# Hybrid layer: windowed attention and an mLSTM branch, gated and merged

A Trainium2 kernel in Tile, and a series of changes to it. Each change is traced through the code, then its result is given.

Phase one runs over two halves of eight 128-row blocks. For each half it normalises the input into float32r high and low parts in `units`, then walks `PLAN`, where `load_w` streams each weight section and TensorE multiplies it into `pj` banks. Sections marked A feed `attn_block`, sections marked M feed `mlstm_block`, and sections marked F produce the convolved `qT` and `kT`, the gates, or both. The branch results and gates go to DRAM tiles `att_d`, `hm_d` and `gate_d`. Phase two reads them back, applies gates and output projections, and writes `out`; data dependencies on tiles and the slots of each tag order all engines.

## The inputs

The reference program's inputs, by name, type and shape:

~~~text
x: float32 [1, 2048, 1024]
meta_tokens: float32 [16, 1024]
norm_pre: float32 [1, 1024]
w_in: float32 [1, 1024, 8712]
attn_sinks: float32 [1, 16]
conv_w: float32 [1, 4, 1024]
conv_b: float32 [1, 1024]
mlstm_gate_bias: float32 [1, 8]
mlstm_head_norm: float32 [1, 1024]
w_attn_out: float32 [1, 1024, 1024]
w_mlstm_out: float32 [1, 1024, 1024]
w_out: float32 [1, 1024, 1024]
norm_post: float32 [1, 1024]
~~~

## The kernel

This version passes the check below.

~~~python
from contextlib import ExitStack
import numpy as np
import concourse.bass as bass
import concourse.tile as tile
from concourse import mybir
from concourse._compat import with_exitstack
F32 = mybir.dt.float32
R = mybir.dt.float32r
BF = mybir.dt.bfloat16
I32 = mybir.dt.int32
AF = mybir.ActivationFunctionType
ALU = mybir.AluOpType
PSUM = bass.MemoryType.PSUM
DRAM = bass.MemoryType.DRAM
D = 1024
SEQ = 2048
NM = 16
KT = D // 128
NB = SEQ // 128
SB = 512
NH = 16
NG = 4
HD = 64
MH = 4
MV = 256
EPS = 1e-6
HALF_BLOCKS = 8
NHALF = NB // HALF_BLOCKS
SBH = HALF_BLOCKS * 128 // SB
BIG = 1e30
C_Q, C_K, C_V, C_AZ, C_MQK, C_MV, C_I, C_F, C_O, C_MZ, C_GA, C_GM = (
    0, 1024, 1280, 1536, 2560, 3584, 4608, 4612, 4616, 5640, 6664, 7688)
def _r(a, n):
    return list(range(a, a + n))
def _plan():
    plan = []
    ft = {}
    for n, base in (("az", C_AZ), ("mz", C_MZ), ("ga", C_GA), ("gm", C_GM)):
        for i in range(8):
            ft[(n, i)] = _r(base + 128 * i, 128)
    for h in range(MH):
        ft[("q", h)] = _r(C_MQK + 128 * h, 128)
        ft[("k", h)] = _r(C_MQK + 512 + 128 * h, 128)
    def fblock(tiles):
        plan.append(("F", tiles, sum((ft[t] for t in tiles), [])))
    def tg(g):
        cols = _r(C_Q + 256 * g, 256) + _r(C_K + 64 * g, 64) + _r(C_V + 64 * g, 64)
        if g == 0:
            cols += _r(C_I, 8)
        plan.append(("A", g, cols))
    def th(h):
        plan.append(("M", h, _r(C_MV + MV * h, MV) + _r(C_O + MV * h, MV)))
    for i in range(4):
        tg(i)
        fblock([("q", i), ("k", i), ("ga", i), ("ga", i + 4)])
        th(i)
        if i < 3:
            fblock([("az", 2 * i), ("az", 2 * i + 1), ("mz", 2 * i), ("mz", 2 * i + 1)])
    fblock([("az", 6), ("az", 7), ("mz", 6), ("mz", 7)])
    fblock([("gm", i) for i in range(4)])
    fblock([("gm", i) for i in range(4, 8)])
    return plan
PLAN = _plan()
@with_exitstack
def hybrid_layer(ctx: ExitStack, tc: tile.TileContext, x, xT, mx, mxT, gpre, w_all, w2, negs, cw, cb,
                 gbias, hnorm, gpost, rope, ident, sel, bmask, out):
    nc = tc.nc
    V, S, G, T = nc.vector, nc.scalar, nc.gpsimd, nc.tensor
    tt, stt, ts = V.tensor_tensor, V.scalar_tensor_tensor, V.tensor_scalar
    def pool(name, bufs=1, space=None, es=ctx):
        kw = {} if space is None else {"space": space}
        return es.enter_context(tc.tile_pool(name=name, bufs=bufs, **kw))
    const = pool("const")
    dram = pool("dram", 1, DRAM)
    units = pool("units", 16)
    wp = pool("wp", 9)
    stage = pool("stage", 5)
    ps_p = pool("ps_p", 2, PSUM)
    ps_s = pool("ps_s", 2, PSUM)
    ps_t = pool("ps_t", 2, PSUM)
    ps_a = pool("ps_a", 2, PSUM)
    def ctile(name, shape, dt=F32):
        return const.tile(shape, dt, name=name)
    def cload(name, src, shape, dt=F32):
        t = ctile(name, shape, dt)
        nc.sync.dma_start(out=t, in_=src)
        return t
    def f(t):
        return t.bitcast(F32)
    ident_t = cload("ident", ident, [128, 128])
    gpre_t = cload("gpre", gpre, [128, KT])
    sink_t = cload("sinks", negs.partition_broadcast(128), [128, NH])
    negs_t = ctile("negs", [128, NH])
    ts(negs_t, sink_t, -1.0, None, ALU.mult)
    cw_t = cload("cw", cw, [128, KT, 4])
    cb_t = cload("cb", cb, [128, KT])
    gb_t = cload("gb", gbias.partition_broadcast(128), [128, 8])
    hn_t = cload("hn", hnorm, [128, KT])
    rope_t = cload("rope", rope, [128, NB + 1, 32])
    sel_t = cload("sel", sel, [NM, 128])
    bm_t = cload("bm", bmask, [128, 4])
    ones_t = ctile("ones", [128, 128])
    G.memset(ones_t, 1.0)
    um_t = ctile("um", [128, 128])
    G.affine_select(um_t, ones_t, pattern=[[1, 128]], compare_op=ALU.is_gt, fill=0.0, base=0, channel_multiplier=-1)
    um_t = um_t.bitcast(I32)
    big_t = ctile("big", [128, 1])
    G.memset(big_t, BIG)
    mh_t = ctile("mhalf", [128, HALF_BLOCKS + 1])
    G.memset(mh_t, -0.5)
    att_d = dram.tile([KT, 128, SEQ], F32, name="att_d")
    hm_d = dram.tile([KT, 128, SEQ], F32, name="hm_d")
    gate_d = {n: dram.tile([KT, 128, SEQ], F32, name=f"{n}_d") for n in ("az", "mz", "ga", "gm")}
    def load_w(src, off, w):
        his, los = [], []
        pri = tc.high_priority()
        pri.__enter__()
        for k in range(KT):
            raw = wp.tile([128, SB], F32, name="wraw", bufs=3)
            nc.sync.dma_start(out=raw[:, :w],
                              in_=src[off + k * 128 * w:off + (k + 1) * 128 * w].rearrange("(p n) -> p n", n=w))
            hi = wp.tile([128, SB], R, name="whi")
            S.copy(hi[:, :w], raw[:, :w])
            lo = wp.tile([128, SB], R, name="wlo")
            tt(lo[:, :w], raw[:, :w], f(hi)[:, :w], ALU.subtract)
            his.append(hi)
            los.append(lo)
        pri.__exit__(None, None, None)
        return his, los
    def rsqrt_mean(ssq, out_rs, n, p=128):
        G.tensor_scalar(ssq, ssq, 1.0 / D, n, ALU.mult, ALU.add)
        G.tensor_tensor(out_rs, ssq, mh_t[:p, :ssq.shape[1]], ALU.pow)
    KM = [ctile(f"km{g}", [128, 2, NM], R) for g in range(NG)]
    VM = [ctile(f"vm{g}", [128, 128], R) for g in range(NG)]
    C_st = [ctile(f"cst{h}", [128, MV + 1]) for h in range(MH)]
    halo = [ctile(f"halo{i}", [128, 3]) for i in range(2 * MH)]
    kcar = [ctile(f"kcar{g}", [128, 2, 128], R) for g in range(NG)]
    vcar = [ctile(f"vcar{g}", [128, 2, HD], R) for g in range(NG)]
    mcar = ctile("mcar", [1, MH])
    V.memset(mcar, 0.0)
    um = ctile("umeta", [128, KT, 80], R)
    G.memset(f(um), 0.0)
    with ExitStack() as es1:
        wk = pool("wk", 2, None, es1)
        def wt(name, shape, dt=F32, bufs=None):
            kw = {} if bufs is None else {"bufs": bufs}
            return wk.tile(shape, dt, name=name, **kw)
        mss = wt("mss", [128, 2], bufs=1)
        for i in range(2):
            xs = stage.tile([128, SB], F32, name="xs")
            nc.sync.dma_start(out=xs[:NM], in_=mx[:, i * SB:(i + 1) * SB])
            S.activation(xs[:NM], xs[:NM], AF.Square, accum_out=mss[:NM, i:i + 1])
        mrs = wt("mrs", [128, 2], bufs=1)
        tt(mrs[:NM, 0:1], mss[:NM, 0:1], mss[:NM, 1:2], ALU.add)
        rsqrt_mean(mrs[:NM, 0:1], mrs[:NM, 1:2], EPS, NM)
        mps = ps_p.tile([128, SB], F32, name="pj")
        T.transpose(out=mps[:, :NM], in_=mrs[:NM, 1:2].broadcast_to([NM, 128]), identity=ident_t[:NM, :NM])
        mu_ = wt("mu", [128, KT, NM], bufs=1)
        nc.sync.dma_start(out=mu_, in_=mxT)
        for k in range(KT):
            stt(mu_[:, k], mu_[:, k], gpre_t[:, k:k + 1], mps[:, :NM], ALU.mult, ALU.mult)
        S.copy(um[:, :, 0:NM], mu_)
        tt(um[:, :, 64:64 + NM], mu_, f(um)[:, :, 0:NM], ALU.subtract)
        def meta_proj(wh, wl, c0, n, dst):
            ps = ps_p.tile([128, SB], F32, name="pj")
            i = 0
            for k in range(KT):
                for w in (wh[k], wl[k]):
                    T.matmul(ps[0:80, :n], lhsT=um[:, k, :], rhs=w[:, c0:c0 + n],
                             start=(i == 0), stop=(i == 2 * KT - 1))
                    i += 1
            tmp = stage.tile([128, SB], F32, name="xs")
            S.copy(tmp[:NM, :n], ps[64:64 + NM, :n])
            tt(dst, ps[0:NM, :n], tmp[:NM, :n], ALU.add)
        def apply_rope(view, pos, nh, p):
            c = rope_t[:p, pos:pos + 1, 0:16].broadcast_to([p, nh, 16])
            sn = rope_t[:p, pos:pos + 1, 16:24].broadcast_to([p, nh, 8])
            sp = rope_t[:p, pos:pos + 1, 24:32].broadcast_to([p, nh, 8])
            a = wt("ropa", [128, 6, 16])
            b = wt("ropb", [128, 6, 16])
            G.tensor_tensor(a[:p, :nh], view[:, :, 0:16], c, ALU.mult)
            G.tensor_tensor(b[:p, :nh, 0:8], view[:, :, 8:16], sn, ALU.mult)
            G.tensor_tensor(b[:p, :nh, 8:16], view[:, :, 0:8], sp, ALU.mult)
            G.tensor_tensor(view[:, :, 0:16], a[:p, :nh], b[:p, :nh], ALU.add)
        GTs = [None] * NHALF
        def gates(c, gt_raw, nb):
            n = nb * 4
            bi = gb_t[:, 0:4].rearrange("p (a h) -> p a h", a=1).broadcast_to([128, nb, 4])
            bf_ = gb_t[:, 4:8].rearrange("p (a h) -> p a h", a=1).broadcast_to([128, nb, 4])
            def gtile(nm):
                return wt(nm, [128, 36], bufs=1)[:, :n]
            def v3(t):
                return t.rearrange("p (a h) -> p a h", h=4)
            li, ff, e, d, w, w2_, p_ = (gtile(x) for x in ("g_li", "g_f", "g_e", "g_d", "g_w", "g_w2", "g_p"))
            tt(v3(li), gt_raw[:, :nb, 0:4], bi, ALU.add)
            tt(v3(ff), gt_raw[:, :nb, 4:8], bf_, ALU.add)
            ts(e, ff, -1.0, None, ALU.mult)
            tt(e, e, ff, ALU.min)
            S.activation(e, e, AF.Exp)
            ts(d, e, 2.0, None, ALU.add)
            V.reciprocal(d, d)
            tt(w, e, d, ALU.mult)
            tt(w2_, w, w, ALU.mult)
            ts(p_, w2_, 1.0 / 17.0, None, ALU.mult)
            for m in (15, 13, 11, 9, 7, 5, 3):
                stt(p_, p_, 1.0 / m, w2_, ALU.add, ALU.mult)
            stt(p_, p_, 1.0, w, ALU.add, ALU.mult)
            ts(ff, ff, 0.0, None, ALU.min)
            stt(ff, p_, -2.0, ff, ALU.mult, ALU.add)
            tr = ps_t.tile([128, SB], F32, name="tr")
            T.transpose(out=tr[:n, 0:128], in_=li, identity=ident_t)
            T.transpose(out=tr[:n, 128:256], in_=ff, identity=ident_t)
            sc = stage.tile([128, SB], F32, name="xs")
            lr = sc[:n, 0:256]
            V.tensor_copy(lr, tr[:n, 0:256])
            X = stage.tile([128, SB], F32, name="xs").rearrange("p (a t) -> p a t", a=4)[:n]
            b = sc[:n, 256:384]
            V.tensor_tensor_scan(b, ones_t[:n], lr[:, 128:256], 0.0, ALU.mult, ALU.add)
            tt(X[:, 0], lr[:, 0:128], b, ALU.subtract)
            cm = sc[:n, 384:512]
            V.tensor_tensor_scan(cm, X[:, 0], X[:, 0], -3.0e38, ALU.max, ALU.max)
            t2 = ps_t.tile([128, SB], F32, name="tr")
            T.transpose(out=t2[0:1, 0:n], in_=b[:, 127:128], identity=ident_t[:n, :n])
            T.transpose(out=t2[0:1, 64:64 + n], in_=cm[:, 127:128], identity=ident_t[:n, :n])
            rl = wt("g_rl", [1, 2, 64], bufs=1)
            V.tensor_copy(rl[:, :, :n], t2[0:1, 0:128].rearrange("p (a n) -> p a n", a=2)[:, :, :n])
            mr = wt("g_mr", [1, 40], bufs=1)
            V.tensor_copy(mr[:, 0:4], mcar)
            for h in range(MH):
                V.tensor_tensor_scan(mr[:, 4 + h:4 + n:4], rl[:, 1, h:n:4], rl[:, 0, h:n:4], mr[:, h:h + 1],
                                     ALU.max, ALU.add)
            V.tensor_copy(mcar, mr[:, n:n + 4])
            T.transpose(out=t2[:n, 128:129], in_=mr[:, 0:n], identity=ident_t[0:1, 0:1])
            m0 = wt("g_m0", [36, 4], bufs=1)[:n]
            V.tensor_copy(m0[:, 0:1], t2[:n, 128:129])
            ts(X[:, 1], cm, m0[:, 0:1], None, ALU.max)
            ml = X[:, 1, 127:128]
            ts(m0[:, 1:2], ml, -1.0, None, ALU.mult)
            S.activation(m0[:, 2:3], ml, AF.Exp, bias=m0[:, 0:1], scale=-1.0)
            tt(X[:, 2], b, X[:, 1], ALU.add)
            S.activation(X[:, 2], X[:, 2], AF.Exp, scale=-1.0)
            ts(X[:, 2], X[:, 2], float(4.0 * np.sqrt(128.0)), None, ALU.mult)
            S.activation(X[:, 3], X[:, 0], AF.Exp, bias=m0[:, 1:2])
            t3 = ps_t.tile([128, SB], F32, name="tr")
            for i in range(4):
                T.transpose(out=t3[:, i * 36:i * 36 + n], in_=X[:, i], identity=ident_t[:n, :n])
            T.transpose(out=t3[:, 144:144 + n], in_=m0[:, 2:3].broadcast_to([n, 128]), identity=ident_t[:n, :n])
            T.transpose(out=t3[:, 180:180 + n], in_=m0[:, 0:1].broadcast_to([n, 128]), identity=ident_t[:n, :n])
            GT = wt("GT", [128, 6, 36], bufs=1)
            V.tensor_copy(GT[:, :, :n], t3[:, 0:216].rearrange("p (a n) -> p a n", a=6)[:, :, :n])
            GTs[c] = GT
        vring = [None]
        kring = [None]
        def attn_meta(g, wh, wl, gt_raw):
            n = 136 if g == 0 else 128
            kv = stage.tile([128, SB], F32, name="xs")[:NM, 0:200]
            meta_proj(wh, wl, 256, n, kv[:, 64:64 + n])
            if g == 0:
                V.tensor_copy(gt_raw[0:NM, 0, :], kv[:, 192:200])
            V.tensor_copy(kv[:, 0:64], kv[:, 64:128])
            apply_rope(kv[:, 0:128].rearrange("p (a d) -> p a d", a=2), NB, 2, NM)
            tr = ps_t.tile([128, SB], F32, name="tr")
            T.transpose(out=tr[:, 0:NM], in_=kv[:, 0:128], identity=ident_t[:NM, :NM])
            T.matmul(tr[:, 64:128], lhsT=sel_t, rhs=kv[:, 128:192], start=True, stop=True)
            S.copy(KM[g][:, 0], tr[:, 0:NM])
            tt(KM[g][:, 1], tr[:, 0:NM], f(KM[g])[:, 0], ALU.subtract)
            S.copy(VM[g][:, 0:64], tr[:, 64:128])
            tt(VM[g][:, 64:128], tr[:, 64:128], f(VM[g])[:, 0:64], ALU.subtract)
        def attn_block(g, b, ps):
            qkv = wt("qkv", [128, 384], bufs=8)
            S.copy(qkv[:, 0:320], ps[:, 0:320])
            S.copy(qkv[:, 320:384], ps[:, 256:320])
            apply_rope(qkv.rearrange("p (h d) -> p h d", d=64), b, 6, 128)
            last = b % HALF_BLOCKS == HALF_BLOCKS - 1
            vt = vcar[g] if last and b < NB - 1 else wt("vt", [128, 2, HD], R, bufs=8)
            vp = vcar[g] if b % HALF_BLOCKS == 0 else vring[0]
            vring[0] = vt
            S.copy(vt[:, 0], ps[:, 320:384])
            tt(vt[:, 1], ps[:, 320:384], f(vt)[:, 0], ALU.subtract)
            tr = ps_t.tile([128, SB], F32, name="tr")
            for i in range(3):
                T.transpose(out=tr[:, 128 * i:128 * i + 128], in_=qkv[:, 128 * i:128 * i + 128], identity=ident_t)
            qs = wt("qs", [128, 2, 2, 128], R)
            tq = tr[:, 0:256].rearrange("p (a t) -> p a t", a=2)
            S.activation(qs[0:64, :, 0, :], tq[0:64], AF.Copy, scale=-0.125)
            S.activation(qs[64:128, :, 1, :], tq[64:128], AF.Copy, scale=-0.125)
            stt(qs[64:128, :, 0, :], tq[0:64], -0.125, f(qs)[0:64, :, 0, :], ALU.mult, ALU.subtract)
            stt(qs[0:64, :, 1, :], tq[64:128], -0.125, f(qs)[64:128, :, 1, :], ALU.mult, ALU.subtract)
            ks = wt("ks", [128, 2, 272], R)
            S.copy(ks[:, 0, 144:272], tr[:, 256:384])
            tt(ks[:, 1, 144:272], tr[:, 256:384], f(ks)[:, 0, 144:272], ALU.subtract)
            G.tensor_copy(ks[:, :, 128:144], f(KM[g]))
            if b > 0:
                src = f(kcar[g]) if b % HALF_BLOCKS == 0 else f(kring[0])[:, :, 144:272]
                V.tensor_copy(ks[:, :, 0:128], src)
            if last and b < NB - 1:
                V.tensor_copy(kcar[g], f(ks)[:, :, 144:272])
            kring[0] = ks
            P = wt("P", [128, 4, 144])
            mn = wt("mn", [128, 16])
            c0 = 0 if b > 0 else 128
            for h in range(4):
                s = (h % 2) * 2 + h // 2
                sp = ps_s.tile([128, SB], F32, name="s")
                for i in range(2):
                    T.matmul(sp[:, c0:272], lhsT=qs[:, h // 2, h % 2, :], rhs=ks[:, i, c0:272],
                             start=(i == 0), stop=(i == 1))
                V.copy_predicated(sp[:, 144:272], um_t, sp[:, 0:128] if b > 0 else big_t.broadcast_to([128, 128]))
                jk = wt("junk", [128, 144], BF)
                ts(jk, sp[:, 128:272], negs_t[:, 4 * g + h:4 * g + h + 1], None, ALU.min, ALU.min,
                   accum_out=mn[:, s:s + 1])
                S.activation(P[:, s], sp[:, 128:272], AF.Exp, bias=mn[:, s:s + 1], scale=-1.0,
                             accum_out=mn[:, 4 + s:5 + s])
            nsv = negs_t[:, 4 * g:4 * g + 4].rearrange("p (pr pa) -> p pa pr", pa=2)
            tt(mn[:, 8:12].rearrange("p (pa pr) -> p pa pr", pa=2), mn[:, 0:4].rearrange("p (pa pr) -> p pa pr", pa=2),
               nsv, ALU.subtract)
            S.activation(mn[:, 8:12], mn[:, 8:12], AF.Exp)
            tt(mn[:, 4:8], mn[:, 4:8], mn[:, 8:12], ALU.add)
            V.reciprocal(mn[:, 12:16], mn[:, 4:8])
            rv = mn[:, 12:16].rearrange("p (s a) -> p s a", a=1)
            Pm = wt("Pm", [128, 4, NM])
            tt(Pm, P[:, :, 0:NM], rv.broadcast_to([128, 4, NM]), ALU.mult)
            tt(P[:, :, NM:], P[:, :, NM:], rv.broadcast_to([128, 4, 128]), ALU.mult)
            tp = ps_t.tile([128, SB], F32, name="tr")
            for s in range(4):
                T.transpose(out=tp[:, 128 * s:128 * s + 128], in_=P[:, s, 16:144], identity=ident_t)
            tm = ps_t.tile([128, SB], F32, name="tr")
            T.transpose(out=tm[0:64, 0:128], in_=Pm.rearrange("p s j -> p (s j)"), identity=ident_t)
            pc = wt("pc", [128, 2, 4, 128], R, bufs=1)
            tpv = tp.rearrange("p (s q) -> p s q", s=4)
            S.copy(pc[:, 0], tpv)
            tt(pc[:, 1], tpv, f(pc)[:, 0], ALU.subtract)
            if b > 0:
                pp = wt("pp", [128, 2, 4, 128], R, bufs=1)
                for i in range(2):
                    G.affine_select(pp[:, i], f(pc)[:, i], pattern=[[0, 4], [-1, 128]], compare_op=ALU.is_gt,
                                    fill=0.0, base=0, channel_multiplier=1)
            for i in range(2):
                G.affine_select(pc[:, i], f(pc)[:, i], pattern=[[0, 4], [1, 128]], compare_op=ALU.is_ge,
                                fill=0.0, base=0, channel_multiplier=-1)
            pm = wt("pm", [128, 128], R, bufs=1)
            S.copy(pm[0:64], tm[0:64, 0:128])
            tt(pm[64:128], tm[0:64, 0:128], f(pm)[0:64], ALU.subtract)
            pmb = wt("pmb", [128, 4, 128], R, bufs=1)
            G.tensor_tensor(pmb, f(pm).rearrange("p (a q) -> p a q", a=1).broadcast_to([128, 4, 128]),
                            bm_t.rearrange("p (s a) -> p s a", a=1).broadcast_to([128, 4, 128]), ALU.mult)
            acc = ps_a.tile([128, SB], F32, name="acc")
            ops = [(VM[g], pmb), (vt.rearrange("p a d -> p (a d)"), pc[:, 0]),
                   (vt.rearrange("p a d -> p (a d)"), pc[:, 1])]
            if b > 0:
                ops += [(vp.rearrange("p a d -> p (a d)"), pp[:, 0]), (vp.rearrange("p a d -> p (a d)"), pp[:, 1])]
            for i, (l, r) in enumerate(ops):
                T.matmul(acc, lhsT=l, rhs=r.rearrange("p s q -> p (s q)"), start=(i == 0), stop=(i == len(ops) - 1))
            bs = wt("bs", [64, SB], bufs=1)
            S.copy(bs, acc[64:128])
            ao = wt("ao", [128, 2, 128])
            aov = ao.rearrange("p a q -> p (a q)")
            tt(aov[0:64], acc[0:64, 0:256], bs[0:64, 0:256], ALU.add)
            tt(aov[64:128], acc[0:64, 256:512], bs[0:64, 256:512], ALU.add)
            nc.sync.dma_start(out=att_d[2 * g:2 * g + 2, :, b * 128:b * 128 + 128].rearrange("a p t -> p a t"), in_=ao)
        def conv_silu(acc, raw, dst, tix, n):
            for i in range(3):
                stt(acc[:, :n], raw[:, i:i + n], cw_t[:, tix, i:i + 1], acc[:, :n], ALU.mult, ALU.add)
            th = stage.tile([128, SB], F32, name="xs")
            S.activation(th[:, :n], acc[:, :n], AF.Tanh, scale=0.5)
            stt(dst, th[:, :n], 1.0, acc[:, :n], ALU.add, ALU.mult)
        def conv_sb(kind, h, ps, dst):
            tix = h if kind == "q" else 4 + h
            raw = wt("raw", [128, SB + 3], bufs=1)
            G.tensor_copy(raw[:, 0:3], halo[tix])
            S.copy(raw[:, 3:], ps)
            acc = stage.tile([128, SB], F32, name="xs")
            S.activation(acc, ps, AF.Identity, bias=cb_t[:, tix:tix + 1], scale=cw_t[:, tix, 3:4])
            G.tensor_copy(halo[tix], raw[:, SB:SB + 3])
            conv_silu(acc, raw, dst, tix, SB)
        kmeta = [None]
        def conv_meta(h, wh, wl):
            qk = stage.tile([128, SB], F32, name="xs")[:NM, 0:256]
            meta_proj(wh, wl, 0, 256, qk)
            tr = ps_t.tile([128, SB], F32, name="tr")
            raw = wt("rawm", [128, 2, NM + 3], bufs=1)
            G.memset(raw, 0.0)
            for i in range(2):
                T.transpose(out=tr[:, 32 * i:32 * i + NM], in_=qk[:, 128 * i:128 * i + 128],
                            identity=ident_t[:NM, :NM])
                V.tensor_copy(raw[:, i, 3:], tr[:, 32 * i:32 * i + NM])
                V.tensor_copy(halo[4 * i + h], raw[:, i, NM:NM + 3])
            acc = wt("caccm", [128, NM], bufs=1)
            S.activation(acc, raw[:, 1, 3:], AF.Identity, bias=cb_t[:, 4 + h:5 + h], scale=cw_t[:, 4 + h, 3:4])
            km = wt("kTm", [128, NM], bufs=1)
            conv_silu(acc, raw[:, 1], km, 4 + h, NM)
            kmeta[0] = km
        def mlstm_meta(h, wh, wl, GT):
            v1 = stage.tile([128, SB], F32, name="xs")[:NM, 0:MV + 1]
            G.memset(v1[:, MV:MV + 1], 1.0)
            meta_proj(wh, wl, 0, MV, v1[:, 0:MV])
            tr = ps_t.tile([128, SB], F32, name="tr")
            T.transpose(out=tr[:NM, 0:128], in_=kmeta[0], identity=ident_t)
            kw = stage.tile([128, SB], F32, name="xs")[:NM, 0:128]
            ts(kw, tr[:NM, 0:128], GT[:NM, 3, h:h + 1], None, ALU.mult)
            acc = ps_a.tile([128, SB], F32, name="acc")
            T.matmul(acc[:, 0:MV + 1], lhsT=kw, rhs=v1, start=True, stop=True)
            V.tensor_copy(C_st[h], acc[:, 0:MV + 1])
        def mlstm_block(h, b, j, ps, qT, kT, GT):
            col = j * 4 + h
            def gc(i):
                return GT[:, i, col:col + 1]
            bl = (b % HALF_BLOCKS) * 128
            q, k = qT[:, bl:bl + 128], kT[:, bl:bl + 128]
            v1 = wt("v1", [128, MV + 1], bufs=3)
            G.memset(v1[:, MV:MV + 1], 1.0)
            S.copy(v1[:, 0:MV], ps[:, 0:MV])
            tho = wt("tho", [128, MV])
            S.activation(tho, ps[:, MV:2 * MV], AF.Tanh, scale=0.5)
            tr = ps_t.tile([128, SB], F32, name="tr")
            T.transpose(out=tr[:, 0:128], in_=gc(1).broadcast_to([128, 128]), identity=ident_t)
            T.transpose(out=tr[:, 256:384], in_=k, identity=ident_t)
            T.matmul(tr[:, 128:256], lhsT=k, rhs=q, start=True, stop=True)
            d = wt("dm", [128, 128])
            ts(d, tr[:, 0:128], gc(0), 0.0, ALU.subtract, ALU.max)
            S.activation(d, d, AF.Exp, scale=-1.0)
            G.affine_select(d, d, pattern=[[1, 128]], compare_op=ALU.is_ge, fill=0.0, base=0, channel_multiplier=-1)
            wi = wt("wi", [128, 128])
            S.activation(wi, tr[:, 0:128], AF.Exp, bias=gc(5), scale=-1.0)
            kw = wt("kw", [128, 128])
            S.activation(kw, tr[:, 256:384], AF.Copy, scale=gc(3))
            tt(wi, q, wi, ALU.mult)
            tt(d, tr[:, 128:256], d, ALU.mult)
            acc = ps_a.tile([128, SB], F32, name="acc")
            T.matmul(acc[:, 0:MV + 1], lhsT=wi, rhs=C_st[h], start=True, stop=False)
            T.matmul(acc[:, 0:MV + 1], lhsT=d, rhs=v1, start=False, stop=True)
            if b < NB - 1:
                su = ps_a.tile([128, SB], F32, name="acc")
                T.matmul(su[:, 0:MV + 1], lhsT=kw, rhs=v1, start=True, stop=True)
                stt(C_st[h], C_st[h], gc(4), su[:, 0:MV + 1], ALU.mult, ALU.add)
            sm = wt("msm", [128, 16])
            stt(tho, tho, 1.0, acc[:, 0:MV], ALU.add, ALU.mult)
            ts(sm[:, 0:1], acc[:, MV:MV + 1], -1.0, gc(2), ALU.mult, ALU.max)
            tt(sm[:, 0:1], sm[:, 0:1], acc[:, MV:MV + 1], ALU.max)
            V.reciprocal(sm[:, 1:2], sm[:, 0:1])
            V.bn_stats(sm[:, 2:8], tho)
            V.bn_aggr(sm[:, 8:10], sm[:, 2:8])
            ts(sm[:, 10:11], sm[:, 9:10], sm[:, 1:2], sm[:, 1:2], ALU.mult, ALU.mult)
            G.tensor_scalar(sm[:, 10:11], sm[:, 10:11], 1.0, 4.0 * EPS, ALU.mult, ALU.add)
            G.tensor_tensor(sm[:, 11:12], sm[:, 10:11], mh_t[:, 0:1], ALU.pow)
            tt(sm[:, 12:13], sm[:, 11:12], sm[:, 1:2], ALU.mult)
            ts(tho, tho, sm[:, 8:9], sm[:, 12:13], ALU.subtract, ALU.mult)
            th = ps_t.tile([128, SB], F32, name="tr")
            for i in range(2):
                T.transpose(out=th[:, 128 * i:128 * i + 128], in_=tho[:, 128 * i:128 * i + 128], identity=ident_t)
            ho = wt("ho", [128, 2, 128])
            S.copy(ho.rearrange("p a t -> p (a t)"), th[:, 0:256])
            nc.sync.dma_start(out=hm_d[2 * h:2 * h + 2, :, b * 128:b * 128 + 128].rearrange("a p t -> p a t"), in_=ho)
        for c in range(NHALF):
            b0 = c * HALF_BLOCKS
            ss = wt("ss", [128, 2, HALF_BLOCKS], bufs=1)
            for i in range(HALF_BLOCKS):
                for j in range(2):
                    xs = stage.tile([128, SB], F32, name="xs")
                    nc.sync.dma_start(out=xs, in_=x[(b0 + i) * 128:(b0 + i + 1) * 128, j * SB:(j + 1) * SB])
                    S.activation(xs, xs, AF.Square, accum_out=ss[:, j, i:i + 1])
            rs = wt("rs", [128, 2, HALF_BLOCKS], bufs=1)
            tt(rs[:, 0], ss[:, 0], ss[:, 1], ALU.add)
            rsqrt_mean(rs[:, 0], rs[:, 1], EPS)
            u = []
            for s in range(SBH):
                pr = ps_a.tile([128, SB], F32, name="acc")
                for i in range(4):
                    T.transpose(out=pr[:, 128 * i:128 * i + 128],
                                in_=rs[:, 1, 4 * s + i:4 * s + i + 1].broadcast_to([128, 128]), identity=ident_t)
                us = []
                t0 = b0 * 128 + s * SB
                for k in range(KT):
                    xs = stage.tile([128, SB], F32, name="xs")
                    nc.sync.dma_start(out=xs, in_=xT[k, :, t0:t0 + SB])
                    stt(xs, xs, gpre_t[:, k:k + 1], pr, ALU.mult, ALU.mult)
                    un = units.tile([128, 2, SB], R, name="un")
                    S.copy(un[:, 0], xs)
                    tt(un[:, 1], xs, f(un)[:, 0], ALU.subtract)
                    us.append(un)
                u.append(us)
            nb = HALF_BLOCKS + (1 if c == 0 else 0)
            gt_raw = wt("gtr", [128, HALF_BLOCKS + 1, 8], bufs=1)
            if c == 0:
                G.memset(gt_raw[:, 0, 0:4], -BIG)
                G.memset(gt_raw[:, 0, 4:8], BIG)
            off = 0
            for kind, arg, cols in PLAN:
                w = len(cols)
                wh, wl = load_w(w_all, off, w)
                off += D * w
                if kind in "AM":
                    if c == 0:
                        if kind == "A":
                            attn_meta(arg, wh, wl, gt_raw)
                        else:
                            mlstm_meta(arg, wh, wl, GTs[c])
                    for i in range(HALF_BLOCKS):
                        ps = ps_p.tile([128, SB], F32, name="pj")
                        us, o = u[i // 4], (i % 4) * 128
                        n = 0
                        for k in range(KT):
                            for a, ww in ((0, wh), (0, wl), (1, wh)):
                                T.matmul(ps[:, :w], lhsT=us[k][:, a, o:o + 128], rhs=ww[k][:, :w],
                                         start=(n == 0), stop=(n == 3 * KT - 1))
                                n += 1
                        j = i + nb - HALF_BLOCKS
                        if kind == "A":
                            if arg == 0:
                                V.tensor_copy(gt_raw[:, j, :], ps[:, 384:392])
                            attn_block(arg, b0 + i, ps)
                        else:
                            mlstm_block(arg, b0 + i, j, ps, qT, kT, GTs[c])
                    if kind == "A" and arg == 0:
                        gates(c, gt_raw, nb)
                else:
                    if arg[0][0] == "q":
                        if c == 0:
                            conv_meta(arg[0][1], wh, wl)
                        qT = wt("qT", [128, HALF_BLOCKS * 128], bufs=1)
                        kT = wt("kT", [128, HALF_BLOCKS * 128], bufs=1)
                    order = [(i, s) for i in range(4) for s in range(SBH)]
                    if arg[0] == ("gm", 4):
                        order = [(i, s) for s in range(SBH) for i in range(4)]
                    for i, s in order:
                        nm, ix = arg[i]
                        ps = ps_p.tile([128, SB], F32, name="pj")
                        n = 0
                        for k in range(KT):
                            for a, ww in ((0, wh), (1, wh), (0, wl)):
                                T.matmul(ps, lhsT=ww[k][:, 128 * i:128 * i + 128], rhs=u[s][k][:, a],
                                         start=(n == 0), stop=(n == 3 * KT - 1))
                                n += 1
                        t0 = b0 * 128 + s * SB
                        if nm in "qk":
                            conv_sb(nm, ix, ps, (qT if nm == "q" else kT)[:, s * SB:(s + 1) * SB])
                            continue
                        th = stage.tile([128, SB], F32, name="xs")
                        S.activation(th, ps, AF.Tanh, scale=0.5)
                        if nm in ("az", "mz"):
                            stt(th, th, 1.0, ps, ALU.add, ALU.mult)
                        nc.sync.dma_start(out=gate_d[nm][ix, :, t0:t0 + SB], in_=th)
    p2 = pool("p2", 2)
    gpost_t = p2.tile([128, D], F32, name="gpost", bufs=1)
    nc.sync.dma_start(out=gpost_t, in_=gpost.partition_broadcast(128))
    def split_unit(src):
        un = units.tile([128, 2, SB], R, name="un")
        S.copy(un[:, 0], src)
        tt(un[:, 1], src, f(un)[:, 0], ALU.subtract)
        return un
    for s in range(SEQ // SB):
        sl = slice(s * SB, (s + 1) * SB)
        part = [None] * KT
        mg = [None] * KT
        for ph, (src, zn, gn) in enumerate(((att_d, "az", "ga"), (hm_d, "mz", "gm"))):
            us = []
            for k in range(KT):
                a = stage.tile([128, SB], F32, name="xs")
                nc.sync.dma_start(out=a, in_=src[k, :, sl])
                z = p2.tile([128, SB], F32, name="zl", bufs=3)
                nc.sync.dma_start(out=z, in_=gate_d[zn][k, :, sl])
                if ph == 0:
                    tt(a, a, z, ALU.mult)
                else:
                    stt(a, a, hn_t[:, k:k + 1], z, ALU.mult, ALU.mult)
                us.append(split_unit(a))
            for nb_ in range(2):
                wh, wl = load_w(w2, (2 * ph + nb_) * D * SB, SB)
                for i in range(4):
                    j = nb_ * 4 + i
                    th = p2.tile([128, SB], F32, name="tl", bufs=3)
                    nc.sync.dma_start(out=th, in_=gate_d[gn][j, :, sl])
                    ps = ps_p.tile([128, SB], F32, name="pj")
                    n = 0
                    for k in range(KT):
                        for a, ww in ((0, wh), (1, wh), (0, wl)):
                            T.matmul(ps, lhsT=ww[k][:, 128 * i:128 * i + 128], rhs=us[k][:, a],
                                     start=(n == 0), stop=(n == 3 * KT - 1))
                            n += 1
                    if ph == 0:
                        part[j] = p2.tile([128, SB], F32, name=f"part{j}", bufs=1)
                        stt(part[j], th, 1.0, ps, ALU.add, ALU.mult)
                    else:
                        stt(th, th, 1.0, ps, ALU.add, ALU.mult)
                        tt(part[j], part[j], th, ALU.add)
                        mg[j] = split_unit(part[j])
        w_o = [load_w(w2, (4 + i) * D * SB, SB) for i in range(1)]
        ys, sss = [], []
        for i in range(4):
            ys.append(p2.tile([128, D], F32, name="y", bufs=4))
            sss.append(p2.tile([128, 4], F32, name="yss", bufs=4))
        for nb_ in range(2):
            wh, wl = w_o[0] if nb_ == 0 else load_w(w2, 5 * D * SB, SB)
            for i in range(4):
                ps = ps_p.tile([128, SB], F32, name="pj")
                n = 0
                for k in range(KT):
                    for a, ww in ((0, wh), (0, wl), (1, wh)):
                        T.matmul(ps, lhsT=mg[k][:, a, 128 * i:128 * i + 128], rhs=ww[k],
                                 start=(n == 0), stop=(n == 3 * KT - 1))
                        n += 1
                y, ss = ys[i], sss[i]
                V.tensor_copy(y[:, nb_ * SB:(nb_ + 1) * SB], ps)
                jk = p2.tile([128, SB], BF, name="jk2")
                S.activation(jk, ps, AF.Square, accum_out=ss[:, nb_:nb_ + 1])
                if nb_ == 1:
                    r0 = s * SB + i * 128
                    xr = p2.tile([128, D], F32, name="xr")
                    nc.sync.dma_start(out=xr, in_=x[r0:r0 + 128, :])
                    tt(ss[:, 2:3], ss[:, 0:1], ss[:, 1:2], ALU.add)
                    rsqrt_mean(ss[:, 2:3], ss[:, 3:4], 16.0 * EPS)
                    stt(y, y, ss[:, 3:4], gpost_t, ALU.mult, ALU.mult)
                    tt(y, y, xr, ALU.add)
                    nc.sync.dma_start(out=out[r0:r0 + 128, :], in_=y)
def _pack(w, cols):
    return np.ascontiguousarray(w[:, cols]).reshape(-1)
def _layout(inputs):
    a = {k: np.asarray(v) for k, v in inputs.items()}
    x = a["x"][0]
    w_in = a["w_in"][0]
    r = {}
    r["x"] = x
    r["xT"] = x.T.reshape(KT, 128, SEQ)
    r["mx"] = a["meta_tokens"]
    r["mxT"] = a["meta_tokens"].T.reshape(KT, 128, NM).transpose(1, 0, 2)
    r["gpre"] = a["norm_pre"][0].reshape(KT, 128).T
    r["w_all"] = np.concatenate([_pack(w_in, cols) for _, _, cols in PLAN])
    r["w2"] = np.concatenate([_pack(a[n][0], slice(i * SB, (i + 1) * SB))
                              for n in ("w_attn_out", "w_mlstm_out", "w_out") for i in range(2)])
    r["negs"] = a["attn_sinks"][0]
    r["cw"] = a["conv_w"][0].T.reshape(KT, 128, 4).transpose(1, 0, 2)
    r["cb"] = a["conv_b"][0].reshape(KT, 128).T
    r["gbias"] = a["mlstm_gate_bias"][0]
    r["hnorm"] = a["mlstm_head_norm"][0].reshape(KT, 128).T
    r["gpost"] = a["norm_post"][0]
    inv = np.float32(500000.0) ** (-np.arange(0, 16, 2, dtype=np.float32) / np.float32(16))
    ang = np.arange(NM + SEQ, dtype=np.float32)[:, None] * inv[None, :].astype(np.float32)
    cos, sin = np.cos(ang), np.sin(ang)
    tab = np.concatenate([cos, cos, -sin, sin], axis=1).astype(np.float32)
    rope = np.zeros((128, NB + 1, 32), np.float32)
    rope[:, :NB] = tab[NM:].reshape(NB, 128, 32).transpose(1, 0, 2)
    rope[:NM, NB] = tab[:NM]
    r["rope"] = rope
    r["ident"] = np.eye(128, dtype=np.float32)
    i = np.arange(128)
    r["sel"] = (i[None, :] % NM == np.arange(NM)[:, None]).astype(np.float32)
    r["bmask"] = ((i[:, None] % 64) // NM == np.arange(4)[None, :]).astype(np.float32)
    return {k: np.ascontiguousarray(v) for k, v in r.items()}
def kernel(**inputs):
    import concourse.bacc as bacc
    from concourse.bass_utils import run_bass_kernel_spmd
    nc = bacc.Bacc("TRN2", target_bir_lowering=False, num_devices=1)
    arrays, args = {}, []
    for name, a in _layout(inputs).items():
        arrays[f"in_{name}"] = a
        args.append(nc.dram_tensor(f"in_{name}", a.shape, mybir.dt.from_np(a.dtype), kind="ExternalInput").ap())
    args.append(nc.dram_tensor("out_0_dram", (SEQ, D), F32, kind="ExternalOutput").ap())
    with tile.TileContext(nc) as tc:
        hybrid_layer(tc, *args)
    r = run_bass_kernel_spmd(nc, [arrays], core_ids=[0])
    return np.asarray(r.results[0]["out_0_dram"]).reshape(1, SEQ, D)
~~~

## The check

Each version is built for the chip and then run in the instruction-level simulator with its race detector on. The run must end, and the outputs must be finite and agree with the reference within bounds. A version can fail by a data race (a PSUM bank conflict among them), a semaphore race, a deadlock, NaN or inf, wrong values, a read of memory that it has not written, or a refusal by the build. The simulator fills memory that was never written with NaN and refuses most reads of bytes that still belong to an earlier tile. Tile gives a tile its slot at its first write; tiles of one tag take their slots in the order in which the code first writes them, while other ready work may be reordered; a deadlock over slots is found when the kernel is built.

## Change 1, to the kernel above

~~~diff
--- before.py
+++ after.py
@@ -74,7 +74,7 @@
     dram = pool("dram", 1, DRAM)
     units = pool("units", 16)
     wp = pool("wp", 9)
-    stage = pool("stage", 5)
+    stage = pool("stage", 6)
     ps_p = pool("ps_p", 2, PSUM)
     ps_s = pool("ps_s", 2, PSUM)
     ps_t = pool("ps_t", 2, PSUM)
@@ -351,8 +351,8 @@
                 ops += [(vp.rearrange("p a d -> p (a d)"), pp[:, 0]), (vp.rearrange("p a d -> p (a d)"), pp[:, 1])]
             for i, (l, r) in enumerate(ops):
                 T.matmul(acc, lhsT=l, rhs=r.rearrange("p s q -> p (s q)"), start=(i == 0), stop=(i == len(ops) - 1))
-            bs = wt("bs", [64, SB], bufs=1)
-            S.copy(bs, acc[64:128])
+            bs = stage.tile([128, SB], F32, name="xs")
+            S.copy(bs[0:64], acc[64:128])
             ao = wt("ao", [128, 2, 128])
             aov = ao.rearrange("p a q -> p (a q)")
             tt(aov[0:64], acc[0:64, 0:256], bs[0:64, 0:256], ALU.add)
~~~

The change deepens the `stage` pool from five to six buffers and takes `bs` in `attn_block` from the shared `xs` tag there instead of from its own single-buffer `wk` tile. Two things are to be checked: whether every earlier `xs` tile can be released without waiting on a `bs` that comes later in that tag's order, and whether the enlarged `stage` pool fits in SBUF in both phases.

`bs` is first written by `S.copy(bs[0:64], acc[64:128])` and last read by the two `tt` calls into `aov`; no other `xs` tile is written between them, and only rows 0 to 63 are read. Elsewhere `attn_meta` holds `tmp` and `kv`, `gates` holds `sc` and `X`, `conv_sb` holds `acc` and `th`. The longest case is `mlstm_meta`, where `v1` stays open over `tmp` and `kw`. At most two are open in code order against six slots, so the last reader of every `xs` tile stands before the first write six places on. No earlier tile waits on a later `bs`.

The SBUF page of the Trainium skill leaves about 208 KiB, or 212,992 B per partition. `const` takes 20,512, `units` 65,536, `wp` 43,008 and `stage` now 12,288, which leaves about 71,648. With tiles rounded to 32 B, `wk` was 71,744 and loses the 2,048 of `bs`, giving 69,696, which fits. In phase two `wk` is closed and `p2` needs 59,520, which fits too.

Verdict: it passes the check.

Result: the version passed the check.

## Change 2, to the kernel above

~~~diff
--- before.py
+++ after.py
@@ -396,7 +396,7 @@
             meta_proj(wh, wl, 0, MV, v1[:, 0:MV])
             tr = ps_t.tile([128, SB], F32, name="tr")
             T.transpose(out=tr[:NM, 0:128], in_=kmeta[0], identity=ident_t)
-            kw = stage.tile([128, SB], F32, name="xs")[:NM, 0:128]
+            kw = wt("kwm", [NM, 128], bufs=1)
             ts(kw, tr[:NM, 0:128], GT[:NM, 3, h:h + 1], None, ALU.mult)
             acc = ps_a.tile([128, SB], F32, name="acc")
             T.matmul(acc[:, 0:MV + 1], lhsT=kw, rhs=v1, start=True, stop=True)
@@ -535,7 +535,7 @@
                         if nm in "qk":
                             conv_sb(nm, ix, ps, (qT if nm == "q" else kT)[:, s * SB:(s + 1) * SB])
                             continue
-                        th = stage.tile([128, SB], F32, name="xs")
+                        th = wt("t512", [128, SB], bufs=4)
                         S.activation(th, ps, AF.Tanh, scale=0.5)
                         if nm in ("az", "mz"):
                             stt(th, th, 1.0, ps, ALU.add, ALU.mult)
~~~

The change moves `kw` of `mlstm_meta` and the gate tile `th` out of the `xs` tag into `wk`, as a single-buffer `kwm` and a four-buffer `t512`. Two things are to be checked: whether `wk` with these added buffers still fits in SBUF beside the other pools, and whether each `t512` slot stays held until its DMA into `gate_d` has read it.

`wt("t512", [128, SB], bufs=4)` is four slots of 2,048 B, so 8,192 B per partition. `wt("kwm", [NM, 128], bufs=1)` has 16 rows, but its 512 B are reserved on every partition. The rest of `wk` is unchanged at 71,744 B: `qkv` alone is eight slots of 1,536, and `qT`, `kT`, `pc` and `pp` are 4,096 each. The sum is 80,448 B.

The SBUF page of the Trainium skill leaves at most 212,992 B usable. `const` takes 20,512, `units` 65,536, `wp` 43,008, and `stage` still has five buffers of 2,048, since input loads, `tmp`, `kv` and others remain on `xs`. That leaves at most 73,696 B, so `wk` is at least 6,752 B too large.

Each `th` is written by `S.activation`, rewritten by `stt` for `az` and `mz`, and read by its DMA into `gate_d`; a slot is released only after all its accessors, the DMA included. That place holds, but the build cannot place `wk`, so nothing runs.

Verdict: the build refuses it.

Result: the version was refused by the build.

~~~text
ValueError: Not enough space for pool "wk" with 78.5625 kb per partition, max_allocated=0 in MemoryType.SB. There was 71.8125 kb per partition left
  Pool allocated at kernel.py:72
  line 659, in kernel: hybrid_layer(tc, *args)
~~~

## Change 3, to the kernel above

~~~diff
--- before.py
+++ after.py
@@ -253,7 +253,7 @@
         kring = [None]
         def attn_meta(g, wh, wl, gt_raw):
             n = 136 if g == 0 else 128
-            kv = stage.tile([128, SB], F32, name="xs")[:NM, 0:200]
+            kv = wt("kvm", [NM, 200], bufs=1)
             meta_proj(wh, wl, 256, n, kv[:, 64:64 + n])
             if g == 0:
                 V.tensor_copy(gt_raw[0:NM, 0, :], kv[:, 192:200])
@@ -267,12 +267,12 @@
             S.copy(VM[g][:, 0:64], tr[:, 64:128])
             tt(VM[g][:, 64:128], tr[:, 64:128], f(VM[g])[:, 0:64], ALU.subtract)
         def attn_block(g, b, ps):
-            qkv = wt("qkv", [128, 384], bufs=8)
+            qkv = wt("qkv", [128, 384])
             S.copy(qkv[:, 0:320], ps[:, 0:320])
             S.copy(qkv[:, 320:384], ps[:, 256:320])
             apply_rope(qkv.rearrange("p (h d) -> p h d", d=64), b, 6, 128)
             last = b % HALF_BLOCKS == HALF_BLOCKS - 1
-            vt = vcar[g] if last and b < NB - 1 else wt("vt", [128, 2, HD], R, bufs=8)
+            vt = vcar[g] if last and b < NB - 1 else wt("vt", [128, 2, HD], R, bufs=3)
             vp = vcar[g] if b % HALF_BLOCKS == 0 else vring[0]
             vring[0] = vt
             S.copy(vt[:, 0], ps[:, 320:384])
~~~

The change gives `kv` of `attn_meta` its own single-buffer `wk` tile `kvm`, and cuts `qkv` from eight buffers to two and `vt` from eight to three. Two things are to be checked: whether three `vt` slots suffice while `vp` still reads the previous block's tile, and whether the order of first writes to `qkv` and the other rings leaves no wait that cannot be met.

`vt` of block b is written by `S.copy(vt[:, 0], ps[:, 320:384])` and the `tt` after it. The `acc` matmuls of block b read it, and those of block b+1 read it as `vp`. Two tiles are therefore open at once. With three slots its slot is asked for three blocks on at the earliest, after block b+1's matmuls in the code. Block 7 writes `vcar[g]` instead, and block 8 reads that as `vp`, so nothing in the ring outlives a half.

`qkv` is written by two copies, rotated in place, and last read by the three transposes of its own block, before block b+2 first writes the same slot. `ks`, with two slots, is last read by block b+1's `V.tensor_copy(ks[:, :, 0:128], src)`, also before block b+2. `kvm` is used once per group, and its last reader, the matmul with `sel_t`, precedes the next group's `meta_proj`. The earliest unissued line thus always finds its slot free. `wk` falls from 71,744 to 60,768 B, well under the roughly 73,696 left beside `stage`.

Verdict: it passes the check.

Result: the version passed the check.

## Change 4, on top of change 3

~~~diff
--- before.py
+++ after.py
@@ -74,7 +74,7 @@
     dram = pool("dram", 1, DRAM)
     units = pool("units", 16)
     wp = pool("wp", 9)
-    stage = pool("stage", 5)
+    stage = pool("stage", 3)
     ps_p = pool("ps_p", 2, PSUM)
     ps_s = pool("ps_s", 2, PSUM)
     ps_t = pool("ps_t", 2, PSUM)
@@ -113,8 +113,6 @@
     gate_d = {n: dram.tile([KT, 128, SEQ], F32, name=f"{n}_d") for n in ("az", "mz", "ga", "gm")}
     def load_w(src, off, w):
         his, los = [], []
-        pri = tc.high_priority()
-        pri.__enter__()
         for k in range(KT):
             raw = wp.tile([128, SB], F32, name="wraw", bufs=3)
             nc.sync.dma_start(out=raw[:, :w],
@@ -125,7 +123,6 @@
             tt(lo[:, :w], raw[:, :w], f(hi)[:, :w], ALU.subtract)
             his.append(hi)
             los.append(lo)
-        pri.__exit__(None, None, None)
         return his, los
     def rsqrt_mean(ssq, out_rs, n, p=128):
         G.tensor_scalar(ssq, ssq, 1.0 / D, n, ALU.mult, ALU.add)
@@ -169,9 +166,9 @@
                     T.matmul(ps[0:80, :n], lhsT=um[:, k, :], rhs=w[:, c0:c0 + n],
                              start=(i == 0), stop=(i == 2 * KT - 1))
                     i += 1
-            tmp = stage.tile([128, SB], F32, name="xs")
-            S.copy(tmp[:NM, :n], ps[64:64 + NM, :n])
-            tt(dst, ps[0:NM, :n], tmp[:NM, :n], ALU.add)
+            tmp = wt("mtmp", [NM, 256], bufs=1)
+            S.copy(tmp[:, :n], ps[64:64 + NM, :n])
+            tt(dst, ps[0:NM, :n], tmp[:, :n], ALU.add)
         def apply_rope(view, pos, nh, p):
             c = rope_t[:p, pos:pos + 1, 0:16].broadcast_to([p, nh, 16])
             sn = rope_t[:p, pos:pos + 1, 16:24].broadcast_to([p, nh, 8])
@@ -210,14 +207,13 @@
             tr = ps_t.tile([128, SB], F32, name="tr")
             T.transpose(out=tr[:n, 0:128], in_=li, identity=ident_t)
             T.transpose(out=tr[:n, 128:256], in_=ff, identity=ident_t)
-            sc = stage.tile([128, SB], F32, name="xs")
-            lr = sc[:n, 0:256]
+            lr = wt("g_lr", [36, 256], bufs=1)[:n]
             V.tensor_copy(lr, tr[:n, 0:256])
-            X = stage.tile([128, SB], F32, name="xs").rearrange("p (a t) -> p a t", a=4)[:n]
-            b = sc[:n, 256:384]
+            X = wt("g_x", [36, 5, 128], bufs=1)[:n]
+            b = wt("g_b", [36, 128], bufs=1)[:n]
             V.tensor_tensor_scan(b, ones_t[:n], lr[:, 128:256], 0.0, ALU.mult, ALU.add)
             tt(X[:, 0], lr[:, 0:128], b, ALU.subtract)
-            cm = sc[:n, 384:512]
+            cm = wt("g_cm", [36, 128], bufs=1)[:n]
             V.tensor_tensor_scan(cm, X[:, 0], X[:, 0], -3.0e38, ALU.max, ALU.max)
             t2 = ps_t.tile([128, SB], F32, name="tr")
             T.transpose(out=t2[0:1, 0:n], in_=b[:, 127:128], identity=ident_t[:n, :n])
@@ -351,8 +347,8 @@
                 ops += [(vp.rearrange("p a d -> p (a d)"), pp[:, 0]), (vp.rearrange("p a d -> p (a d)"), pp[:, 1])]
             for i, (l, r) in enumerate(ops):
                 T.matmul(acc, lhsT=l, rhs=r.rearrange("p s q -> p (s q)"), start=(i == 0), stop=(i == len(ops) - 1))
-            bs = wt("bs", [64, SB], bufs=1)
-            S.copy(bs, acc[64:128])
+            bs = wt("t512", [128, SB], bufs=4)
+            S.copy(bs[0:64], acc[64:128])
             ao = wt("ao", [128, 2, 128])
             aov = ao.rearrange("p a q -> p (a q)")
             tt(aov[0:64], acc[0:64, 0:256], bs[0:64, 0:256], ALU.add)
@@ -361,21 +357,21 @@
         def conv_silu(acc, raw, dst, tix, n):
             for i in range(3):
                 stt(acc[:, :n], raw[:, i:i + n], cw_t[:, tix, i:i + 1], acc[:, :n], ALU.mult, ALU.add)
-            th = stage.tile([128, SB], F32, name="xs")
+            th = wt("t512", [128, SB], bufs=4)
             S.activation(th[:, :n], acc[:, :n], AF.Tanh, scale=0.5)
             stt(dst, th[:, :n], 1.0, acc[:, :n], ALU.add, ALU.mult)
         def conv_sb(kind, h, ps, dst):
             tix = h if kind == "q" else 4 + h
-            raw = wt("raw", [128, SB + 3], bufs=1)
+            raw = wt("raw", [128, SB + 3])
             G.tensor_copy(raw[:, 0:3], halo[tix])
             S.copy(raw[:, 3:], ps)
-            acc = stage.tile([128, SB], F32, name="xs")
+            acc = wt("t512", [128, SB], bufs=4)
             S.activation(acc, ps, AF.Identity, bias=cb_t[:, tix:tix + 1], scale=cw_t[:, tix, 3:4])
             G.tensor_copy(halo[tix], raw[:, SB:SB + 3])
             conv_silu(acc, raw, dst, tix, SB)
         kmeta = [None]
         def conv_meta(h, wh, wl):
-            qk = stage.tile([128, SB], F32, name="xs")[:NM, 0:256]
+            qk = wt("qkm", [NM, 256], bufs=1)
             meta_proj(wh, wl, 0, 256, qk)
             tr = ps_t.tile([128, SB], F32, name="tr")
             raw = wt("rawm", [128, 2, NM + 3], bufs=1)
@@ -391,12 +387,12 @@
             conv_silu(acc, raw[:, 1], km, 4 + h, NM)
             kmeta[0] = km
         def mlstm_meta(h, wh, wl, GT):
-            v1 = stage.tile([128, SB], F32, name="xs")[:NM, 0:MV + 1]
+            v1 = wt("v1m", [NM, MV + 1], bufs=1)
             G.memset(v1[:, MV:MV + 1], 1.0)
             meta_proj(wh, wl, 0, MV, v1[:, 0:MV])
             tr = ps_t.tile([128, SB], F32, name="tr")
             T.transpose(out=tr[:NM, 0:128], in_=kmeta[0], identity=ident_t)
-            kw = stage.tile([128, SB], F32, name="xs")[:NM, 0:128]
+            kw = wt("kwm", [NM, 128], bufs=1)
             ts(kw, tr[:NM, 0:128], GT[:NM, 3, h:h + 1], None, ALU.mult)
             acc = ps_a.tile([128, SB], F32, name="acc")
             T.matmul(acc[:, 0:MV + 1], lhsT=kw, rhs=v1, start=True, stop=True)
@@ -535,7 +531,7 @@
                         if nm in "qk":
                             conv_sb(nm, ix, ps, (qT if nm == "q" else kT)[:, s * SB:(s + 1) * SB])
                             continue
-                        th = stage.tile([128, SB], F32, name="xs")
+                        th = wt("t512", [128, SB], bufs=4)
                         S.activation(th, ps, AF.Tanh, scale=0.5)
                         if nm in ("az", "mz"):
                             stt(th, th, 1.0, ps, ALU.add, ALU.mult)
~~~

The change cuts `stage` to three buffers, drops the high priority in `load_w`, gives `raw` two buffers, and moves many `xs` temporaries and `bs` into `wk` tiles, several sharing a four-buffer `t512`. Two things are to be checked: whether `acc`, `th` and `bs` can share the `t512` slots without a circular wait, and whether the enlarged `wk` fits in SBUF beside the other pools.

`conv_sb` first writes `acc` with `S.activation(acc, ps, AF.Identity, ...)`, then `conv_silu` first writes `th`; both are last read by `stt(dst, th[:, :n], 1.0, acc[:, :n], ALU.add, ALU.mult)`. `bs` ends with the two `tt` calls into `aov`, and the gate `th` ends with its DMA. At most two `t512` tiles are open in code order against four slots, so every reader stands before the write that reuses its slot. The three `xs` slots now serve only loads, each consumed before the next is written. Dropping the priority in `load_w` alters preference only; the weight tiles keep their readers and order.

The version it starts from has a `wk` of 60,768 B. Added are `t512` 8,192, the four gate tiles 4,608, the second `raw` 2,080, `mtmp` 1,024, `qkm` 1,024, `v1m` 1,056 and `kwm` 512; `bs` gives back 2,048. That is 77,216. By the SBUF page of the Trainium skill about 208 KiB are usable; `const`, `units`, `wp` and the 6,144 of `stage` leave about 77,792, so it fits.

Verdict: it passes the check.

Result: the version passed the check.

## Change 5, on top of change 4

~~~diff
--- before.py
+++ after.py
@@ -392,7 +392,7 @@
             meta_proj(wh, wl, 0, MV, v1[:, 0:MV])
             tr = ps_t.tile([128, SB], F32, name="tr")
             T.transpose(out=tr[:NM, 0:128], in_=kmeta[0], identity=ident_t)
-            kw = wt("kwm", [NM, 128], bufs=1)
+            kw = stage.tile([128, SB], F32, name="xs")[:NM, 0:128]
             ts(kw, tr[:NM, 0:128], GT[:NM, 3, h:h + 1], None, ALU.mult)
             acc = ps_a.tile([128, SB], F32, name="acc")
             T.matmul(acc[:, 0:MV + 1], lhsT=kw, rhs=v1, start=True, stop=True)
@@ -531,7 +531,7 @@
                         if nm in "qk":
                             conv_sb(nm, ix, ps, (qT if nm == "q" else kT)[:, s * SB:(s + 1) * SB])
                             continue
-                        th = wt("t512", [128, SB], bufs=4)
+                        th = stage.tile([128, SB], F32, name="xs")
                         S.activation(th, ps, AF.Tanh, scale=0.5)
                         if nm in ("az", "mz"):
                             stt(th, th, 1.0, ps, ALU.add, ALU.mult)
~~~

The change returns `kw` of `mlstm_meta` and the gate tile `th` to the `xs` tag of the three-buffer `stage` pool, leaving `bs` and the convolution tiles on `t512`. Two things are to be checked: whether three `xs` slots serve `kw`, `th` and the next half's input loads without a circular wait, and whether each `th` keeps its slot until the DMA into `gate_d` has read it.

`kw` is written by `ts(kw, tr[:NM, 0:128], ...)` and read by the matmul into `acc`; beside it `v1` is `v1m` and `tmp` is `mtmp`, both in `wk`. The gate `th` is written by `S.activation`, rewritten by `stt` for `az` and `mz`, and read by one DMA. In code order each `xs` tile has its last access before the next one's first write, so one is open against three slots. The next half's `nc.sync.dma_start(out=xs, in_=x[...` comes after the last `gm` tile; for a slot its first three wait only for `th` DMAs, which for data wait only for their own activations, and the rest wait only for readers of earlier loads. No circle exists.

The DMA into `gate_d` is an accessor of `th`, and a slot is released only after all accessors. The write that reuses the slot three tiles on is therefore held until that DMA has finished reading. On size, `wk` loses the 512 B of `kwm` and keeps `t512` for `bs`, `acc` and the convolution `th`: 76,704 B, under the roughly 77,792 left beside three `stage` buffers.

Verdict: it passes the check.

Result: the version passed the check.

## Change 6, on top of change 4

~~~diff
--- before.py
+++ after.py
@@ -74,7 +74,7 @@
     dram = pool("dram", 1, DRAM)
     units = pool("units", 16)
     wp = pool("wp", 9)
-    stage = pool("stage", 3)
+    stage = pool("stage", 5)
     ps_p = pool("ps_p", 2, PSUM)
     ps_s = pool("ps_s", 2, PSUM)
     ps_t = pool("ps_t", 2, PSUM)
@@ -113,6 +113,8 @@
     gate_d = {n: dram.tile([KT, 128, SEQ], F32, name=f"{n}_d") for n in ("az", "mz", "ga", "gm")}
     def load_w(src, off, w):
         his, los = [], []
+        pri = tc.high_priority()
+        pri.__enter__()
         for k in range(KT):
             raw = wp.tile([128, SB], F32, name="wraw", bufs=3)
             nc.sync.dma_start(out=raw[:, :w],
@@ -123,6 +125,7 @@
             tt(lo[:, :w], raw[:, :w], f(hi)[:, :w], ALU.subtract)
             his.append(hi)
             los.append(lo)
+        pri.__exit__(None, None, None)
         return his, los
     def rsqrt_mean(ssq, out_rs, n, p=128):
         G.tensor_scalar(ssq, ssq, 1.0 / D, n, ALU.mult, ALU.add)
@@ -249,7 +252,7 @@
         kring = [None]
         def attn_meta(g, wh, wl, gt_raw):
             n = 136 if g == 0 else 128
-            kv = wt("kvm", [NM, 200], bufs=1)
+            kv = stage.tile([128, SB], F32, name="xs")[:NM, 0:200]
             meta_proj(wh, wl, 256, n, kv[:, 64:64 + n])
             if g == 0:
                 V.tensor_copy(gt_raw[0:NM, 0, :], kv[:, 192:200])
@@ -347,8 +350,8 @@
                 ops += [(vp.rearrange("p a d -> p (a d)"), pp[:, 0]), (vp.rearrange("p a d -> p (a d)"), pp[:, 1])]
             for i, (l, r) in enumerate(ops):
                 T.matmul(acc, lhsT=l, rhs=r.rearrange("p s q -> p (s q)"), start=(i == 0), stop=(i == len(ops) - 1))
-            bs = wt("t512", [128, SB], bufs=4)
-            S.copy(bs[0:64], acc[64:128])
+            bs = wt("bs", [64, SB], bufs=1)
+            S.copy(bs, acc[64:128])
             ao = wt("ao", [128, 2, 128])
             aov = ao.rearrange("p a q -> p (a q)")
             tt(aov[0:64], acc[0:64, 0:256], bs[0:64, 0:256], ALU.add)
@@ -357,7 +360,7 @@
         def conv_silu(acc, raw, dst, tix, n):
             for i in range(3):
                 stt(acc[:, :n], raw[:, i:i + n], cw_t[:, tix, i:i + 1], acc[:, :n], ALU.mult, ALU.add)
-            th = wt("t512", [128, SB], bufs=4)
+            th = stage.tile([128, SB], F32, name="xs")
             S.activation(th[:, :n], acc[:, :n], AF.Tanh, scale=0.5)
             stt(dst, th[:, :n], 1.0, acc[:, :n], ALU.add, ALU.mult)
         def conv_sb(kind, h, ps, dst):
@@ -392,7 +395,7 @@
             meta_proj(wh, wl, 0, MV, v1[:, 0:MV])
             tr = ps_t.tile([128, SB], F32, name="tr")
             T.transpose(out=tr[:NM, 0:128], in_=kmeta[0], identity=ident_t)
-            kw = wt("kwm", [NM, 128], bufs=1)
+            kw = stage.tile([128, SB], F32, name="xs")[:NM, 0:128]
             ts(kw, tr[:NM, 0:128], GT[:NM, 3, h:h + 1], None, ALU.mult)
             acc = ps_a.tile([128, SB], F32, name="acc")
             T.matmul(acc[:, 0:MV + 1], lhsT=kw, rhs=v1, start=True, stop=True)
@@ -531,7 +534,7 @@
                         if nm in "qk":
                             conv_sb(nm, ix, ps, (qT if nm == "q" else kT)[:, s * SB:(s + 1) * SB])
                             continue
-                        th = wt("t512", [128, SB], bufs=4)
+                        th = stage.tile([128, SB], F32, name="xs")
                         S.activation(th, ps, AF.Tanh, scale=0.5)
                         if nm in ("az", "mz"):
                             stt(th, th, 1.0, ps, ALU.add, ALU.mult)
~~~

The change restores five `stage` buffers, the high priority in `load_w`, the separate `bs`, and `xs` for `kv`, `kw` and both `th` tiles, while `acc` of `conv_sb` stays on `t512`. Two things are to be checked: whether high-priority weight loads and the `xs` first-write order admit a schedule without a circular slot wait, and whether `stage` and `wk` together fit in SBUF.

The `xs` tag now holds the loads, `kv`, `kw`, the convolution `th` and the gate `th`; `tmp` is `mtmp`, `v1` is `v1m` and `qk` is `qkm`, all in `wk`. `kv` ends with the matmul with `sel_t`, `kw` with the matmul into `acc`, and each `th` with its `stt` or DMA, all before the next `xs` first write. `load_w` waits only for matmuls of earlier sections and for the copies and subtractions that empty `wraw`, none of which needs a later load. No circular wait exists there.

The version it starts from has a `wk` of 77,216 B. Moving `kv` and `kw` out removes 800 and 512; the separate `bs` adds 2,048. `acc = wt("t512", [128, SB], bufs=4)` in `conv_sb` still reserves all 8,192 B for a single user. The sum is 77,952.

Meanwhile `stage` grows from 6,144 to 10,240 B. Of the at most 212,992 usable, `const` 20,512, `units` 65,536, `wp` 43,008 and `stage` leave at most 73,696. `wk` exceeds that by at least 4,256 B, and the build cannot place it.

Verdict: the build refuses it.

Result: the version was refused by the build.

~~~text
ValueError: Not enough space for pool "wk" with 76.125 kb per partition, max_allocated=0 in MemoryType.SB. There was 71.8125 kb per partition left
  Pool allocated at kernel.py:72
  line 658, in kernel: hybrid_layer(tc, *args)
~~~

## Change 7, to the kernel above

~~~diff
--- before.py
+++ after.py
@@ -417,8 +417,7 @@
             T.transpose(out=tr[:, 256:384], in_=k, identity=ident_t)
             T.matmul(tr[:, 128:256], lhsT=k, rhs=q, start=True, stop=True)
             d = wt("dm", [128, 128])
-            ts(d, tr[:, 0:128], gc(0), 0.0, ALU.subtract, ALU.max)
-            S.activation(d, d, AF.Exp, scale=-1.0)
+            S.activation(d, tr[:, 0:128], AF.Exp, bias=gc(0), scale=-1.0)
             G.affine_select(d, d, pattern=[[1, 128]], compare_op=ALU.is_ge, fill=0.0, base=0, channel_multiplier=-1)
             wi = wt("wi", [128, 128])
             S.activation(wi, tr[:, 0:128], AF.Exp, bias=gc(5), scale=-1.0)
@@ -535,7 +534,7 @@
                         if nm in "qk":
                             conv_sb(nm, ix, ps, (qT if nm == "q" else kT)[:, s * SB:(s + 1) * SB])
                             continue
-                        th = stage.tile([128, SB], F32, name="xs")
+                        th = wt("t512", [128, SB], bufs=4)
                         S.activation(th, ps, AF.Tanh, scale=0.5)
                         if nm in ("az", "mz"):
                             stt(th, th, 1.0, ps, ALU.add, ALU.mult)
~~~

The change computes `d` in `mlstm_block` with one biased `Exp` activation instead of a clamped subtraction followed by `Exp`, and moves the gate tile `th` to a four-buffer `t512` in `wk`. Two things are to be checked: whether every entry of `d` that the clamp altered is replaced by `affine_select`, and whether `wk` with `t512` added fits in SBUF beside the other pools.

`gc(0)` holds `X[:, 0]` on partition s, and `tr[:, 0:128]` holds `X[:, 1]` along t. `X[:, 1]` is at least the running maximum `cm` of `X[:, 0]`, so for t ≥ s the difference is never negative and the clamp did nothing. For t < s the clamp could act, and `affine_select` with `ALU.is_ge` on t − s fills exactly those entries with 0.0. Every altered entry is replaced. Their exponent, however, has lost its bound, and above 88.7 `Exp` would write inf before the select discards it: a possible second fault under the check's rule on inf, which depends on the inputs.

`wt("t512", [128, SB], bufs=4)` adds 8,192 B to a `wk` of 71,744, giving 79,936. `stage` keeps five buffers, 10,240 B, since the other `xs` users remain. With `const` 20,512, `units` 65,536 and `wp` 43,008, the at most 212,992 usable leave at most 73,696. `wk` is at least 6,240 B too large. Pools are placed during the build, before any `Exp` runs, so this fault is met first.

Verdict: the build refuses it.

Result: the version was refused by the build.

~~~text
ValueError: Not enough space for pool "wk" with 78.0625 kb per partition, max_allocated=0 in MemoryType.SB. There was 71.8125 kb per partition left
  Pool allocated at kernel.py:72
  line 658, in kernel: hybrid_layer(tc, *args)
~~~
